# A change to a kernel

A Trainium2 kernel in raw Bass. Each change is traced through the code before it is run; then its result is given, and at the end why.

## The inputs

From the reference program:

~~~python
D_MODEL = 1024
BATCH = 1
SEQ = 2048
DEPTH = 1
DEC_BATCH = 8
DEC_SEQ = 4
PAST_LEN = 8192
PAGE_SIZE = 128
HEAD_DIM = 64
MIX_WIDTH = D_MODEL
N_HEADS_SB = (MIX_WIDTH // HEAD_DIM) // 2
N_HEADS_DIL = MIX_WIDTH // HEAD_DIM - N_HEADS_SB
W_SB = N_HEADS_SB * HEAD_DIM
W_DIL = N_HEADS_DIL * HEAD_DIM
DILATIONS = ((128, 1), (512, 4), (2048, 16))
W_MAX = max(w for w, _ in DILATIONS)
ROT_DIM = HEAD_DIM // 4
ROPE_THETA = 500000.0
Q_BLOCK = 128
PLE_DIM = 256
SB_BIAS_INIT = -8.0
EPS = 1e-6
kernel_name = "hymba_stickbreak_dilated_decoder_step"
_drawn_inputs = setup_inputs
def setup_inputs(seed: int = 0) -> dict:
    key = jax.random.key(seed)
    ks = jax.random.split(key, 24)
    f32 = jnp.float32
    n_pages = PAST_LEN // PAGE_SIZE
    n_used = DEC_BATCH * n_pages
    n_phys = n_used + max(1, n_used // 4)
    n_buf = min(W_MAX, PAST_LEN)
    nrm = lambda k, shp, sc=1.0: jax.random.normal(k, shp, f32) * sc
    page_table = jax.random.permutation(ks[0], n_phys)[:n_used].reshape(DEC_BATCH, n_pages).astype(jnp.int32)
    return {
        "x_prompt": nrm(ks[1], (BATCH, SEQ, D_MODEL)),
        "x_sample": nrm(ks[2], (DEC_BATCH, DEC_SEQ, D_MODEL)),
        "cache_k_sb": nrm(ks[3], (DEPTH, n_phys, PAGE_SIZE, N_HEADS_SB, HEAD_DIM)),
        "cache_v_sb": nrm(ks[4], (DEPTH, n_phys, PAGE_SIZE, N_HEADS_SB, HEAD_DIM)),
        "cache_k_win": nrm(ks[5], (DEPTH, DEC_BATCH, n_buf, N_HEADS_DIL, HEAD_DIM)),
        "cache_v_win": nrm(ks[6], (DEPTH, DEC_BATCH, n_buf, N_HEADS_DIL, HEAD_DIM)),
        "page_table": page_table,
        "p_prompt": nrm(ks[7], (DEPTH, BATCH, SEQ, PLE_DIM)),
        "p_sample": nrm(ks[8], (DEPTH, DEC_BATCH, DEC_SEQ, PLE_DIM)),
        "attn_norm": 1.0 + nrm(ks[9], (DEPTH, D_MODEL), 0.02),
        "w_in": nrm(ks[10], (DEPTH, D_MODEL, 4 * MIX_WIDTH), D_MODEL ** -0.5),
        "sb_bias": SB_BIAS_INIT + nrm(ks[18], (DEPTH, N_HEADS_SB), 0.1),
        "q_norm_dil": 1.0 + nrm(ks[11], (DEPTH, HEAD_DIM), 0.02),
        "k_norm_dil": 1.0 + nrm(ks[12], (DEPTH, HEAD_DIM), 0.02),
        "out_norm_sb": 1.0 + nrm(ks[13], (DEPTH, W_SB), 0.02),
        "out_norm_dil": 1.0 + nrm(ks[14], (DEPTH, W_DIL), 0.02),
        "w_out": nrm(ks[15], (DEPTH, MIX_WIDTH, D_MODEL), MIX_WIDTH ** -0.5),
        "w_ple": nrm(ks[16], (DEPTH, PLE_DIM, D_MODEL), PLE_DIM ** -0.5),
        "w_ple_gate": nrm(ks[17], (DEPTH, D_MODEL, D_MODEL), D_MODEL ** -0.5),
    }
def setup_inputs(seed=0):
    import zlib
    import numpy as np
    out = dict(_drawn_inputs(seed))
    spreads = {}
    factors = {'attn_norm': 2.82,
     'q_norm_dil': 8.0,
     'k_norm_dil': 3.121,
     'out_norm_sb': 8.0,
     'out_norm_dil': 8.0}
    for name, (base, spread) in spreads.items():
        noise = np.random.default_rng([zlib.crc32(name.encode()), seed]).standard_normal(out[name].shape)
        drawn = base * np.exp(spread * noise) if base else spread * noise
        out[name] = __import__('jax').numpy.asarray(drawn.astype(out[name].dtype))
    for name, factor in factors.items():
        out[name] = (out[name] * factor).astype(out[name].dtype)
    return out
~~~

## The kernel

This version passes the check below. Parts that the changes do not touch are left out, as marked.

~~~python
import math
import concourse.bass as bass
from concourse import mybir
from contextlib import ExitStack
F32 = mybir.dt.float32
F32R = mybir.dt.float32r
I32 = mybir.dt.int32
ALU = mybir.AluOpType
ACT = mybir.ActivationFunctionType
AX = mybir.AxisListType
P = 128
D = 1024
SEQ = 2048
DEC_B, DEC_S = 8, 4
NS = DEC_B * DEC_S
H, DH = 8, 64
W = H * DH
PAIRS = H // 2
# ... lines 19 to 22 left out
TILES = SEQ // P
KC = D // P
# ... lines 25 to 28 left out
class Mem:
# ... lines 30 to 40 left out
    def sem(self, name):
        self.used.append(self.nc.alloc_semaphore(name=f"{self.tag}_{name}"))
        return self.used[-1]
    def sems(self, name, n):
        return [self.sem(f"{name}{i}") for i in range(n)]
# ... lines 46 to 48 left out
        engine=mybir.EngineType.Activation, ins=[], outs=[]))
def flat(ap):
    n = len(ap.shape)
    if n == 5:
        return ap.rearrange("a b s h d -> (a b s) (h d)")
    return ap
def hold(eng, sem, value):
    eng.wait_ge(sem, value)
    if not isinstance(value, int):
        eng.sem_inc(TICK[0], 1)
TICK = [None]
def steps(eng, body):
    for item in (0, 1, 2):
        body(item, item % 2, item // 2)
    with eng.Fori(1, TILES // 2 - 1) as o:
        body(1 + 2 * o, 1, o)
        body(2 + 2 * o, 0, o + 1)
    for item in (TILES - 1, TILES):
        body(item, item % 2, item // 2)
def following(item, slot, use):
    return item + 1, 1 - slot, use + slot
def first(item):
# ... lines 71 to 83 stand in the diff
    C0 = half * GROUPS * W
    C1 = GROUPS * W
    QK_STEPS = 6
    ctx = ExitStack()
    with ctx:
# ... lines 89 to 103 left out
        else:
            x_in = m.sb("x_in", [P, 2, D])
            junk = m.sb("junk", [P, D])
            ident = m.sb("ident", [P, P])
            ps_T = m.ps("ps_T", [P, 2, 512])
        ps_G = m.ps("ps_G", [P, GROUPS, 512])
        w_loaded = m.sems("w_loaded", 4)
        w_hi_done = m.sem("w_hi_done")
        w_split = m.sem("w_split")
        consts = m.sem("consts")
        norm_loaded = m.sem("norm_loaded")
        mhalf_set = m.sem("mhalf_set")
        x_loaded = m.sems("x_loaded", 2)
        grp_done = m.sem("grp_done")
        evacuated = m.sem("evacuated")
        stored = [m.sems(f"stored{g}_", 2) for g in range(GROUPS)]
# ... lines 120 to 156 left out
        def loaded(eng, c):
            if c < AHEAD:
                eng.wait_ge(ahead_loaded[c], 16)
            else:
                eng.wait_ge(w_loaded[c % 4], 16 * ((c - AHEAD) // 4 + 1))
        def kept(item, slot):
            n = rows_of(item)
            by_chunk = "p (c r) -> p c r"
            hi, lo, scale = t["xT_hi"][bass.ts(item, P), :], t["xT_lo"][bass.ts(item, P), :], t["x_scale"][bass.ts(item, P), :]
# ... lines 166 to 170 left out
        def _(sp):
# ... lines 172 to 174 left out
            if not mixer_b:
                sp.dma_start(ident[:, :], t["ident"][:, :]).then_inc(consts, 16)
# ... lines 177 to 186 left out
            if mixer_b:
                for i, n in enumerate(("q_norm_dil", "k_norm_dil")):
                    sp.dma_start(g_qk[:, i, :], t[n][0:1, :].to_broadcast([P, DH])).then_inc(consts, 16)
                sp.dma_start(rope[:, :, :], t["rope"].rearrange("n p r -> p n r")).then_inc(consts, 16)
            def load(item, slot):
                n = rows_of(item)
                sp.dma_start(x_in[0:n, slot, :], x_p[bass.ts(item - 1, P), :]).then_inc(x_loaded[slot], 16)
            def body(item, slot, use):
# ... lines 195 to 201 stand in the diff
                                .then_inc(ahead_loaded[c], 16)
                if not last(item) and mixer_b:
# ... lines 204 to 233 left out
        def _(pool):
            nc.gpsimd.memset(mhalf[:, :], -0.5).then_inc(mhalf_set, 1)
            hold(pool, mhalf_set, 1)
            def rms(item, slot, use):
# ... lines 238 to 242 left out
                nc.gpsimd.tensor_scalar(stat[0:n, slot, 1:2], stat[0:n, slot, 0:1], 1.0 / D, EPS,
                                        ALU.mult, ALU.add).then_inc(mean_done, 1)
# ... lines 245 to 271 left out
        def _(dve):
            dve.wait_ge(norm_loaded, 16)
            def split(c):
                k, cols = c // 2, slice((c % 2) * D, (c % 2 + 1) * D)
# ... lines 276 to 279 left out
            def low_parts(item, slot, use):
# ... lines 281 to 283 left out
                for b in range(2):
                    dve.wait_ge(hi_done, 2 * item + b + 1)
                    src = ps_T[:, b, :].rearrange("p (c r) -> p c r", r=P)[:, :, 0:n]
# ... lines 287 to 331 left out
        def _(act):
            load_exp_ln_table(nc, act)
            act.wait_ge(norm_loaded, 16)
            def high_w(c):
                k, cols = c // 2, slice((c % 2) * D, (c % 2 + 1) * D)
# ... lines 337 to 339 left out
            def high_parts(item, slot, use):
# ... lines 341 to 346 left out
                for b in range(2):
                    act.wait_ge(x_turned, 2 * item + b + 1)
                    src = ps_T[:, b, :].rearrange("p (c r) -> p c r", r=P)[:, :, 0:n]
                    nc.scalar.activation(xT_hi[:, slot, 4 * b:4 * b + 4, 0:n], src, ACT.Copy).then_inc(hi_done, 1)
            def body(item, slot, use):
# ... lines 352 to 356 left out
                for g in range(GROUPS):
# ... lines 358 to 361 left out
                    nc.scalar.activation(out[0:n, slot, g * W:(g + 1) * W], ps_G[0:n, g, :], ACT.Copy,
                                         scale=stat[0:n, slot, r:r + 1]).then_inc(evacuated, 1)
# ... lines 364 to 380 left out
        def _(pe):
            def turn(item, slot, use):
# ... lines 383 to 392 left out
            def body(item, slot, use):
# ... lines 394 to 398 left out
                if first(item):
                    for k in range(KC):
                        pe.wait_ge(w_split, 2 * k + 2)
                        for g in range(GROUPS):
                            cols = slice(g * W, (g + 1) * W)
# ... lines 404 to 414 left out
                for g in range(GROUPS):
                    if not first(item):
                        pe.wait_ge(evacuated, GROUPS * item - GROUPS + g + 1)
                    for k in range(KC):
                        cols = slice(g * W, (g + 1) * W)
# ... lines 420 to 426 left out
                    if g == 1 and not last(item) and not mixer_b:
                        turn(*following(item, slot, use))
            if not mixer_b:
                pe.wait_ge(consts, 16)
                turn(0, 0, 0)
            steps(pe, body)
def stick_breaking_prompt(nc, t, held, pair_loaded, dil_qk_loaded):
    QT = 512 // P
    NQ = TILES // QT
    STEPS = []
    for Q in range(NQ):
        for s in range(QT * Q + QT):
# ... lines 439 to 445 stand in the diff
        return (g // NP,) + STEPS[g % NP]
    def first_col(g):
        p, Q, j, s = step(g)
        return max(0, j - QT * Q) * P
    def diagonal(g):
        p, Q, j, s = step(g)
        return j >= QT * Q
    def scaled_to(g):
# ... lines 454 to 480 stand in the diff
        ident = m.sb("ident", [P, P])
        ident_r = m.sb("ident_r", [P, P], F32R)
# ... lines 483 to 494 left out
        qk_in = held[:, :].rearrange("p (a n d) -> p a n d", a=2, d=P)
        v_all = m.sb("v_all", [P, TILES, W])
        T_hi = m.sb("T_hi", [P, 2, 2, SEQ], F32R)
        T_lo = m.sb("T_lo", [P, 2, 2, SEQ], F32R)
        el = m.sb("el", [P, 2, 2, 512])
        sp_ = m.sb("sp", [P, 2, 2, 512])
# ... lines 501 to 503 left out
        E = m.sb("E", [P, 3, 512])
        LE = m.sb("LE", [P, 2, 512])
        acc = m.sb("acc", [P, 2, 512])
        o_out = m.sb("o_out", [P, 2, TILES, P])
# ... lines 508 to 518 stand in the diff
        z_done = m.sem("z_done")
        exp_done = m.sem("exp_done")
        ln_done = m.sem("ln_done")
# ... lines 522 to 527 left out
        a_done = m.sem("a_done")
        av_done = m.sem("av_done")
        L_read = m.sem("L_read")
# ... lines 531 to 553 stand in the diff
            else:
# ... lines 555 to 581 stand in the diff
            nc.gpsimd.memset(lift[:, :], 0.0).then_inc(zeroed, 1)
            pool.wait_ge(zeroed, 2)
            for r in range(0, P, 32):
                nc.gpsimd.memset(lift[r:r + 1, :], 1.0).then_inc(zeroed, 1)
            def high(g):
                c, b = first_col(g), g % 2
                for h in range(2):
                    pool.wait_ge(sp_done, 2 * g + h + 1)
# ... lines 590 to 602 stand in the diff
            dve.wait_ge(zeroed, 6)
            nc.vector.tensor_copy(lift_r[:, :], lift[:, :]).then_inc(set_up, 1)
            nc.vector.tensor_scalar(later_r[:, :], suffix[:, 0, :], -NEG, None, ALU.mult).then_inc(set_up, 1)
            dve.wait_ge(set_up, 5)
            nc.vector.tensor_tensor(bias_lo[:, :], bias[:, :], bias_hi[:, :].bitcast(F32), ALU.subtract).then_inc(set_up, 1)
            dve.wait_ge(set_up, 6)
            for h in range(2):
                for n, part in enumerate((bias_hi, bias_lo)):
                    r = slice(h * DH + 32 * n, h * DH + 32 * n + 32)
                    nc.vector.tensor_copy(bias_at[r, :], part[r, h:H:2].bitcast(F32)).then_inc(set_up, 1)
            dve.wait_ge(set_up, 10)
            for h in range(2):
                nc.vector.tensor_copy(all_r[:, h, (1 - h) * DH:(2 - h) * DH], zeros[:, 0:DH]).then_inc(set_up, 1)
# ... lines 616 to 626 stand in the diff
                    dve.wait_ge(ln_done, g + 1)
                if g >= 2:
                    dve.wait_ge(lo_done, 2 * g + h - 3)
                nc.vector.scalar_tensor_tensor(out=sp_[:, b, h, c:512], in0=Z[:, z(g), h, c:512], scalar=LINEAR,
                                               in1=el[:, b, h, c:512], op0=ALU.max, op1=ALU.min).then_inc(sp_done, 1)
            def low(g, h):
                c, b = first_col(g), g % 2
                dve.wait_ge(hi_done, 2 * g + h + 1)
                nc.vector.tensor_tensor(sp_lo[:, b, h, c:512], sp_[:, b, h, c:512],
                                        sp_hi[:, b, h, c:512].bitcast(F32), ALU.subtract).then_inc(lo_done, 1)
            def scale(g):
                p, Q, j, s = step(g)
                c, c0 = first_col(g), 512 if s == 0 else first_col(g - 1)
                dve.wait_ge(av_done, g + 1)
                if s == 0 and NQ * p + Q >= 2:
                    dve.wait_ge(o_turned, NQ * p + Q - 1)
                if c < c0:
                    op = nc.vector.tensor_copy(acc[:, Q % 2, c:c0], L[:, c:c0])
                if c0 < 512:
                    dve.wait_ge(E_done, scaled_to(g))
                    op = nc.vector.tensor_tensor(LE[:, g % 2, c0:512], L[:, c0:512], E[:, g % 3, c0:512], ALU.mult)
                op.then_inc(L_read, 1)
            def add(g):
                p, Q, j, s = step(g)
                if s > 0:
                    c0 = first_col(g - 1)
                    dve.wait_ge(L_read, g + 1)
                    if scaled_to(g) > 1:
# ... lines 655 to 692 stand in the diff
                if g >= 2:
                    act.wait_ge(sp_done, 2 * g - 2)
                nc.scalar.activation(el[:, g % 2, :, c:512], Z[:, z(g), :, c:512], ACT.Exp).then_inc(exp_done, 1)
            def ln(g):
                c = first_col(g)
                act.wait_ge(exp_done, g + 1)
                nc.scalar.activation(el[:, g % 2, :, c:512], el[:, g % 2, :, c:512], ACT.Ln, bias=1.0).then_inc(ln_done, 1)
            def weights(g):
                c = first_col(g)
                act.wait_ge(sum_done, 2 * g + 2)
                if g >= 2:
                    act.wait_ge(av_done, g - 1)
                nc.scalar.activation(a[:, g % 2, :, c:512], Z[:, z(g), :, c:512], ACT.Exp).then_inc(a_done, 1)
            def left(g):
                c0 = first_col(g - 1)
                act.wait_ge(total_done, totals_to(g - 1))
# ... lines 709 to 750 stand in the diff
                    nc.tensor.matmul(Z[:, z(g), h, c:512], lift_r[r, :], bias_row[r, p, c:512], start=True, stop=False,
                                     skip_group_check=True)
                if diagonal(g):
                    for h in range(2):
                        nc.tensor.matmul(Z[:, z(g), h, c:c + P], ident_r[:, :], later_r[:, :], start=False, stop=False,
                                         skip_group_check=True)
                for n, (kt, qt) in enumerate(((T_hi, T_hi), (T_lo, T_hi), (T_hi, T_lo))):
                    for h in range(2):
                        r = slice(h * DH, (h + 1) * DH)
                        mm = nc.tensor.matmul(Z[:, z(g), h, c:512], kt[r, p % 2, 1, keys], qt[r, p % 2, 0, qs],
                                              start=False, stop=(n == 2), skip_group_check=True)
                        if n == 2:
# ... lines 763 to 768 stand in the diff
                                     stop=False, skip_group_check=True)
                for h in range(2):
                    pe.wait_ge(lo_done, 2 * g + h + 1)
                    nc.tensor.matmul(Z[:, z(g), h, c:512], suf_r[:, :], sp_lo[:, b, h, c:512], start=False,
                                          stop=True, skip_group_check=True).then_inc(sum_done, 1)
            def totals(g):
                c, b, (p, Q, j, s) = first_col(g), g % 2, step(g)
                if j == 0:
                    return
                if scaled_to(g) > 0:
                    pe.wait_ge(E_done, scaled_to(g))
                for n, part in enumerate((sp_hi, sp_lo)):
                    for h in range(2):
                        mm = nc.tensor.matmul(total[:, c:512], all_r[:, h, :], part[:, b, h, c:512],
                                              start=(s == 0 and n == 0 and h == 0), stop=(j == 1 and n == 1 and h == 1),
                                              skip_group_check=True)
                mm.then_inc(total_done, 1)
            def weigh(g):
                c, (p, Q, j, s) = first_col(g), step(g)
                if p == 0 and s == 0 and Q < 2:
                    pe.wait_ge(v_loaded[Q], 16)
                pe.wait_ge(a_done, g + 1)
                if g > 0:
                    pe.wait_ge(L_read, g)
                for h in range(2):
# ... lines 794 to 817 stand in the diff
        sp.dma_start(view[:, i, :, :], src.rearrange("(n p) c -> p n c", p=P)[:, :, p * P:(p + 1) * P]).then_inc(loaded, 16)
def paged_constants(held):
    C, views, at = H * DEC_S, {}, 0
    for name, rows, shape in (("ident", P, (P,)), ("own", P, (W,)), ("pick", P, (DEC_S,)), ("newer", P, (P,)),
# ... lines 822 to 824 left out
        view = held[0:rows, at:at + size]
        views[name] = view.rearrange("p (a b) -> p a b", a=shape[0]) if len(shape) == 2 else view
        at += size
    return views
def load_paged_constants(sp, t, held, loaded):
    v = paged_constants(held)
    sp.dma_start(v["qk_new"][:, 0, :], t["q_sb_s"]).then_inc(loaded, 16)
    sp.dma_start(v["qk_new"][:, 1, :], flat(t["k_sb_s"])).then_inc(loaded, 16)
    sp.dma_start(v["v_new"], flat(t["v_sb_s"])).then_inc(loaded, 16)
    for name, src in (("ident", "ident"), ("own", "own_head4"), ("pick", "pick4"), ("newer", "newer"), ("every", "every"),
                      ("spread", "spread"), ("fresh", "fresh")):
        sp.dma_start(v[name], t[src]).then_inc(loaded, 16)
    for c in range(P // DEC_S):
        h = c % H
        sp.dma_start(v["bias"][c * DEC_S:(c + 1) * DEC_S, :], t["sb_bias"][0:1, h:h + 1].to_broadcast([DEC_S, 1])) \
            .then_inc(loaded, 16)
def dilated_prompt(nc, t, held, dil_qk_loaded, paged_loaded):
    DILS = (1, 4, 16)
# ... lines 843 to 847 left out
    NI = len(ITEMS)
    G = NI * PAIRS
    FILLS = 8
    CLOSES = [br == 2 or x % 4 == 2 for br, x in ITEMS]
    GROUPS = sum(CLOSES)
# ... lines 853 to 880 left out
    with ctx:
        m = Mem(nc, ctx, "dil")
        ident = m.sb("ident", [P, P])
# ... lines 884 to 888 left out
        T_hi = m.sb("T_hi", [P, 2, 2, SEQ], F32R)
        T_lo = m.sb("T_lo", [P, 2, 2, SEQ], F32R)
# ... lines 891 to 896 left out
        o_out = m.sb("o_out", [P, 2, TILES, P])
        Z = m.ps("Z", [P, 4, 512])
        ps_T = m.ps("ps_T", [P, 2, 512])
        O = m.ps("O", [P, 512])
        OB = m.ps("OB", [P, 512])
        ident_loaded = m.sem("ident_loaded")
        masks_loaded = m.sem("masks_loaded")
        consts_r = m.sem("consts_r")
        v_loaded = m.sems("v_loaded", 2)
        qk_odd_loaded = m.sem("qk_odd_loaded")
        turned = m.sem("turned")
        turn_hi = m.sem("turn_hi")
        turn_lo = m.sem("turn_lo")
# ... lines 910 to 917 left out
        o_turned = m.sem("o_turned")
# ... lines 919 to 928 left out
        def _(sp):
            sp.dma_start(ident[:, :], t["ident"][:, :]).then_inc(ident_loaded, 16)
            def load_v(b):
                p, br = b // NB, b % NB
                cols, runs = slice(p * P, (p + 1) * P), TILES // DILS[br]
# ... lines 934 to 951 left out
        def _(pool):
            def store(b):
                p, br = b // NB, b % NB
                cols, runs = slice(p * P, (p + 1) * P), TILES // DILS[br]
# ... lines 956 to 971 left out
        def _(dve):
# ... lines 973 to 976 left out
            def low(p, f, src):
                dve.wait_ge(turn_hi, FILLS * p + f + 1)
                cols = slice((f % 4) * 512, (f % 4 + 1) * 512)
# ... lines 980 to 1005 left out
            def put_out(g):
                p, br, x = item(g)
                b, x4 = branch(g), x - x % 4
                dve.wait_ge(o_turned, group(g) + 1)
                dve.wait_ge(inv_done, group(g) + 1)
                if x4 == 0 and b >= 2:
                    dve.wait_ge(stored[b % 2], 2 * 16 * dmas_to(b - 2))
                nc.vector.tensor_tensor(o_out[:, b % 2, x4:x4 + 4, :].rearrange("p n (h d) -> p (n h) d", d=DH),
                                        OB[:, :].rearrange("p (n d) -> p n d", d=DH),
                                        inv[:, group(g) % 2, :, :].rearrange("p n h -> p (n h)").unsqueeze(2)
                                        .to_broadcast([P, 8, DH]), ALU.mult).then_inc(o_scaled, 1)
                if ends(g):
                    dve.wait_ge(ln_done, b + 1)
                    nc.vector.tensor_tensor(lse[:, b % 2, :, :], lse[:, b % 2, :, :], keep[:, b % 2, 0, :, :],
                                            ALU.subtract).then_inc(lse_done, 1)
# ... lines 1021 to 1035 left out
        def _(act):
            load_exp_ln_table(nc, act)
            def high(p, f, src):
                act.wait_ge(turned, FILLS * p + f + 1)
                nc.scalar.activation(T_hi[:, p % 2, f // 4, (f % 4) * 512:(f % 4 + 1) * 512], src, ACT.Copy).then_inc(turn_hi, 1)
# ... lines 1041 to 1045 left out
            def weights(g):
                p, br, x = item(g)
                b, nt = branch(g), count(g)
                w = 512 // nt
                for h in range(2):
                    act.wait_ge(max_done, 2 * g + h + 1)
                    if g >= 2:
                        act.wait_ge(pt_done[h], g - 1)
                    for n in range(nt):
                        cols = slice(n * w, (n + 1) * w)
                        e = nc.scalar.activation(sc[:, g % 2, h, cols], Z[:, 2 * (g % 2) + h, cols], ACT.Exp,
                                                 bias=keep[:, b % 2, 0, x + n, h:h + 1],
                                                 accum_out=keep[:, b % 2, 1, x + n, h:h + 1])
                    e.then_inc(exp_done, 1)
# ... lines 1060 to 1134 left out
            def turn_out(g):
                pe.wait_ge(oT_copied, group(g) + 1)
                for n in range(4):
                    tr = nc.tensor.transpose(OB[:, n * P:(n + 1) * P], oT[:, n * P:(n + 1) * P], ident[:, :])
                tr.then_inc(o_turned, 1)
# ... lines 1140 to 1168 left out
def stick_breaking_sample(nc, t, held, paged_loaded):
    C = H * DEC_S
    NC = 4
    GP = 4
# ... lines 1173 to 1176 left out
    RING = 2 * NC
    LANES = PAGE // GP
    GROUPS = PAGES // GP
    TB = 4
    ctx = ExitStack()
    with ctx:
        m = Mem(nc, ctx, "sbs")
        views = paged_constants(held)
        ident, own, pick, newer, every, spread, bias, fresh, qk_new, v_new = (
            views[n] for n in ("ident", "own", "pick", "newer", "every", "spread", "bias", "fresh", "qk_new", "v_new"))
        every_table = m.sb("every_table", [P, DEC_B * PAGES], I32)
        page_f = m.sb("page_f", [P, DEC_B * GROUPS])
        rows = m.sb("rows", [P, DEC_B * GROUPS], I32)
# ... lines 1190 to 1203 left out
        sp_ = m.sb("sp", [P, CK])
        S = m.sb("S", [P, CK])
# ... lines 1206 to 1212 left out
        Z = m.ps("Z", [P, 512])
        AT = m.ps("AT", [P, 512])
# ... lines 1215 to 1227 left out
        k_loaded = m.sems("k_loaded", RING)
        v_loaded = m.sems("v_loaded", RING)
# ... lines 1230 to 1242 left out
        a_done = m.sem("a_done")
# ... lines 1244 to 1419 left out
            def weights(n):
                act.wait_ge(arg_done, n + 1)
                nc.scalar.activation(a[:, :], a[:, :], ACT.Exp).then_inc(a_done, 1)
# ... lines 1423 to 1500 left out
            def weigh(n):
                b, s = n // NSB, n % NSB
                for j in range(NC):
                    q = NC * n + j
                    pe.wait_ge(v_loaded[q % RING], 16 * (q // RING + 1))
                pe.wait_ge(aT_copied, n + 1)
                if s == 0:
                    if b > 0:
                        pe.wait_ge(o_masked, b)
                    nc.tensor.matmul(O[0:C, :], aT_new[:, b, :], v_new[:, :], start=True, stop=False)
                for i in range(GP):
                    for j in range(NC):
                        mm = nc.tensor.matmul(O[j * C:(j + 1) * C, :], aT[:, i, j * C:(j + 1) * C], v_ring[:, (NC * n + j) % RING, i, :],
                                              start=(s == 0 and i == 0 and j > 0), stop=(s == NSB - 1 and i == GP - 1))
                mm.then_inc(av_done, 1)
# ... lines 1516 to 1553 left out
def dilated_sample(nc, t):
    C = H * DEC_S
    E = 4
    STEPS = DEC_B // E
    NA = 512 // P
# ... lines 1559 to 1561 left out
    with ctx:
        m = Mem(nc, ctx, "dls")
        ident = m.sb("ident", [P, P])
# ... lines 1565 to 1584 left out
        F = m.ps("F", [P, 512])
        O = m.ps("O", [P, 512])
        R = m.ps("R", [P, 512])
        consts = m.sem("consts")
# ... lines 1589 to 1593 left out
        k_loaded = m.sems("k_loaded", E)
        v_loaded = m.sems("v_loaded", 2)
        v_new_loaded = m.sem("v_new_loaded")
        turned = m.sem("turned")
# ... lines 1598 to 1676 left out
            def weights(st):
                dve.wait_ge(consts, 16 * 4)
                dve.wait_ge(scored, 2 * st + 2)
                if st > 0:
                    dve.wait_ge(p_turned, st)
                nc.vector.tensor_tensor(s[:, 0:1024], Sc[:, :, :].rearrange("p a c -> p (a c)"), mask[:, 0:1024], ALU.add)
                nc.vector.tensor_tensor(s[:, 1024:KEYS], F[:, 0:DEC_S], mask[:, 1024:KEYS], ALU.add).then_inc(masked, 1)
                dve.wait_ge(masked, st + 1)
                nc.vector.tensor_reduce(stat[:, st, 0:1], s[:, :], AX.X, ALU.max, negate=True).then_inc(max_done, 1)
                dve.wait_ge(exp_done, st + 1)
                nc.vector.tensor_tensor(s[:, :], s[:, :], count[:, :], ALU.mult).then_inc(counted, 1)
                dve.wait_ge(counted, st + 1)
                nc.vector.tensor_reduce(stat[:, st, 1:2], s[:, :], AX.X, ALU.add).then_inc(summed, 1)
                dve.wait_ge(summed, st + 1)
                nc.vector.reciprocal(stat[:, st, 2:3], stat[:, st, 1:2]).then_inc(inv_done, 1)
                dve.wait_ge(p_turned, st + 1)
                nc.vector.tensor_copy(pT[:, NA:NT, :], ps_T[:, 1, :].rearrange("p (n c) -> p n c", c=P)).then_inc(p_copied[1], 1)
# ... lines 1694 to 1795 left out
def merge(nc, t):
    PC = PLE // P
    N = TILES + 1
    ctx = ExitStack()
    with ctx:
# ... lines 1801 to 1821 left out
        ident = m.sb("ident", [P, P])
        T = m.ps("T", [P, 2, 512])
# ... lines 1824 to 1826 left out
        consts = m.sem("consts")
# ... lines 1828 to 2097 left out
            def high(i, hi, hi_done, turned):
                n = rows_of(i)
                for b in range(2):
                    act.wait_ge(turned, 2 * i + b + 1)
                    src = T[:, b, :].rearrange("p (c r) -> p c r", r=P)[:, :, 0:n]
                    nc.scalar.activation(hi[:, 4 * b:4 * b + 4, 0:n], src, ACT.Copy).then_inc(hi_done, 1)
# ... lines 2104 to 2235 left out
def build(nc, t):
# ... lines 2237 to 2243 left out
    with nc.semaphore("tick") as tick:
        TICK[0] = tick
        ahead_loaded = [nc.alloc_semaphore(name=f"ahead_loaded{c}") for c in range(4)]
        pair_loaded = [nc.alloc_semaphore(name=f"pair_loaded{x}") for x in range(4)]
        dil_qk_loaded = nc.alloc_semaphore(name="dil_qk_loaded")
        paged_loaded = nc.alloc_semaphore(name="paged_loaded")
        with nc.sbuf_tensor("held", [P, 2 * TILES * P], F32) as held:
# ... lines 2251 to 2279 left out
    before = np.where(k >= q, 0.0, NEG)
# ... lines 2281 to 2301 left out
    entry, new_tok = np.arange(NS)[None, None, :] // DEC_S, np.arange(NS)[None, None, :] % DEC_S
# ... lines 2303 to 2323 left out
~~~

## The check

Each version is built for the chip and then run in the instruction-level simulator with its race detector on. The run must end, and the outputs must be finite and agree with the reference within bounds. A version can fail by a data race, a semaphore race, a deadlock, NaN or inf, wrong values, a read of memory that it has not written, or a refusal by the build. The simulator fills memory that was never written with NaN and refuses most reads of bytes that still belong to an earlier tile. The race detector takes semaphore waits and drains, with what follows from them, as order. Queue order serves between TensorE's matmuls and transposes, except in the row-tile case below; on another engine it does not order a compute instruction's write after an earlier compute instruction's read, whatever the distance. It also counts as data races, when nothing orders them, two engines on one PSUM bank and 32-partition quadrant, reads included; two matmuls from different row tiles of one tiling mode into one bank and quadrant; and two Pool instructions in which different Q7 cores both read or both write the same 16 partitions, the cores being counted from each operand's start partition. A wait on an engine's compute instruction covers its earlier compute instructions. Most reads of SBUF or PSUM bytes last written under another tensor's name are refused, padding included.

## Change 1, to the kernel above

~~~diff
--- before.py
+++ after.py
@@ -71,13 +71,12 @@
     return isinstance(item, int) and item == 0
 def last(item):
     return isinstance(item, int) and item == TILES
-def load_prompt_pair(sp, t, held, p, loaded):
+def load_prompt_quarter(sp, t, held, p, Q, loaded):
     qk_in = held[:, :].rearrange("p (a n d) -> p a n d", a=2, d=P)
-    rows = [r.rearrange("(n p) c -> p n c", p=P) for r in (t["q_sb"], flat(t["k_sb_p"]))]
-    for n in range(2):
-        tiles = slice(n * TILES // 2, (n + 1) * TILES // 2)
-        for i in range(2):
-            sp.dma_start(qk_in[:, i, tiles, :], rows[i][:, tiles, p * P:(p + 1) * P]).then_inc(loaded[2 * i + n], 16)
+    tiles = slice(Q * TILES // 4, (Q + 1) * TILES // 4)
+    for i, src in enumerate((t["q_sb"], flat(t["k_sb_p"]))):
+        rows = src.rearrange("(n p) c -> p n c", p=P)
+        sp.dma_start(qk_in[:, i, tiles, :], rows[:, tiles, p * P:(p + 1) * P]).then_inc(loaded[Q], 16)
 def project(nc, t, half, held, ahead_loaded, pair_loaded):
     mixer_b = half == 1
     GROUPS = 4
@@ -195,7 +194,8 @@
                 n = rows_of(item)
                 if isinstance(item, int) and item == TILES - 1:
                     if mixer_b:
-                        load_prompt_pair(sp, t, held, 0, pair_loaded)
+                        for Q in range(4):
+                            load_prompt_quarter(sp, t, held, 0, Q, pair_loaded)
                     else:
                         for c in range(4):
                             sp.dma_start(next_rows[:, c, :], w_rows[:, c // 2, C1 + (c % 2) * D:C1 + (c % 2 + 1) * D]) \
@@ -439,7 +439,9 @@
             STEPS.append((Q, QT * Q + QT - 1 - s, s))
     NP = len(STEPS)
     G = NP * PAIRS
-    FILLS = 4
+    NALL = NQ * PAIRS
+    EARLY = 2
+    PIECES = 3
     ZS = 3
     LINEAR = 30.0
     def step(g):
@@ -454,27 +456,29 @@
         return g + 1 - NQ * (g // NP) - sum(x[2] == 0 for x in STEPS[:g % NP + 1])
     def totals_to(g):
         return g + 1 - NQ * (g // NP) - sum(x[1] == 0 for x in STEPS[:g % NP + 1])
-    def closing(p, Q):
-        return NP * p + max(n for n, x in enumerate(STEPS) if x[0] == Q)
-    FILL_AT = {}
-    for p in range(PAIRS):
-        for f in range(FILLS):
-            FILL_AT.setdefault(0 if p == 0 else NP * (p - 1) + 8 * (f + 1), []).append(("fill", p, f))
-    TURN_AT = {closing(p, Q) + 5: ("turn", p, Q) for p in range(PAIRS) for Q in range(NQ)}
-    SLOTS = []
-    for g in range(G):
-        SLOTS += FILL_AT.get(g, [])
-        if g in TURN_AT:
-            SLOTS.append(TURN_AT[g])
-        SLOTS.append(("step", g, None))
-    K = len(SLOTS)
-    SLOTS.append(("turn", PAIRS - 1, NQ - 1))
-    SLOT = {x: n % ZS for n, x in enumerate(SLOTS)}
-    TAKEN_FROM = {x: SLOTS[n - ZS] for n, x in enumerate(SLOTS) if n >= ZS}
+    def quarter(g):
+        return NQ * step(g)[0] + step(g)[1]
+    def closing(n):
+        return NP * (n // NQ) + max(i for i, x in enumerate(STEPS) if x[0] == n % NQ)
     def z(g):
-        return SLOT["step", g, None]
-    def entry(k):
-        return SLOTS[k] if 0 <= k < K else (None, None, None)
+        return g % ZS
+    def fills_to(n):
+        return min(n, EARLY) if n <= EARLY else EARLY + PIECES * (n - EARLY)
+    def fill_at(g):
+        p, Q, j, s = step(g)
+        n = quarter(g) + EARLY
+        if s >= PIECES or n >= NALL:
+            return None
+        t0 = QT * (n % NQ)
+        a, b = ((0, 1), (1, 3), (3, 4))[s]
+        return fills_to(n) + s, n // NQ, t0 + a, t0 + b
+    def fill_cols(g):
+        c = first_col(g)
+        p, piece_p, a, b = fill_at(g)
+        return slice(c - (b - a) * P, c)
+    def turn_at(g):
+        n = quarter(g) - EARLY
+        return n if step(g)[3] == 0 and n >= 0 else None
     ctx = ExitStack()
     with ctx:
         m = Mem(nc, ctx, "sbp")
@@ -508,11 +512,11 @@
         Z = m.ps("Z", [P, ZS, 2, 512])
         total = m.ps("total", [P, 512])
         L = m.ps("L", [P, 512])
+        ident_loaded = m.sem("ident_loaded")
         consts = m.sem("consts")
         zeroed = m.sem("zeroed")
         set_up = m.sem("set_up")
         v_loaded = m.sems("v_loaded", 2)
-        q_loaded, k_loaded = pair_loaded[0:2], pair_loaded[2:4]
         turned = m.sem("turned")
         turn_hi = m.sem("turn_hi")
         turn_lo = m.sem("turn_lo")
@@ -531,23 +535,16 @@
         acc_done = m.sem("acc_done")
         o_turned = m.sem("o_turned")
         o_copied = m.sem("o_copied")
-        o_stored = m.sem("o_stored")
-        q_rows = t["q_sb"].rearrange("(n p) c -> p n c", p=P)
-        k_rows = flat(t["k_sb_p"]).rearrange("(n p) c -> p n c", p=P)
+        o_stored = m.sems("o_stored", 2)
         v_rows = flat(t["v_sb_p"]).rearrange("(n p) c -> p n c", p=P)
         o_rows = t["o_sb"].rearrange("(n p) c -> p n c", p=P)
         block = ctx.enter_context(nc.Block())
-        def wait_free(eng, entry):
-            last_use = TAKEN_FROM.get(entry)
-            if last_use is None:
+        def wait_free(eng, g):
+            if g < ZS:
+                if g > 0:
+                    eng.wait_ge(turn_lo, g)
                 return
-            kind, x, y = last_use
-            if kind == "step":
-                eng.wait_ge(a_done, x + 1)
-            elif kind == "fill":
-                eng.wait_ge(turn_lo, FILLS * x + y + 1)
-            else:
-                eng.wait_ge(o_copied, NQ * x + y + 1)
+            eng.wait_ge(a_done, g - ZS + 1)
         def wait_split_read(eng, g):
             if step(g)[2] == 0:
                 eng.wait_ge(sum_done, 2 * g + 2)
@@ -555,27 +552,30 @@
                 eng.wait_ge(total_done, totals_to(g))
         @block.sync
         def _(sp):
-            sp.dma_start(ident[:, :], t["ident"][:, :]).then_inc(consts, 16)
+            sp.dma_start(ident[:, :], t["ident"][:, :]).then_inc(ident_loaded, 16)
             sp.dma_start(suffix[:, :, :], t["suffix"].rearrange("a p c -> p a c")).then_inc(consts, 16)
             sp.dma_start(bias[:, :], t["sb_bias"][0:1, :].to_broadcast([P, H])).then_inc(consts, 16)
-            for p in range(PAIRS):
-                if p > 0:
-                    sp.wait_ge(turned, FILLS * p)
-                    load_prompt_pair(sp, t, held, p, pair_loaded)
-                if p == 0:
-                    for n, tiles in enumerate((slice(0, QT), slice(QT, TILES))):
-                        sp.dma_start(v_all[:, tiles, :], v_rows[:, tiles, :]).then_inc(v_loaded[n], 16)
-                else:
-                    sp.wait_ge(o_copied, NQ * p)
-                    sp.dma_start(o_rows[:, :, (p - 1) * P:p * P], o_out[:, (p - 1) % 2, :, :]).then_inc(o_stored, 16)
-            sp.wait_ge(turned, FILLS * PAIRS)
-            load_dilated_qk(sp, t, held, 0, dil_qk_loaded)
+            for n, tiles in enumerate((slice(0, QT), slice(QT, TILES))):
+                sp.dma_start(v_all[:, tiles, :], v_rows[:, tiles, :]).then_inc(v_loaded[n], 16)
+            for n in range(NALL):
+                if n + NQ < NALL:
+                    sp.wait_ge(turned, fills_to(n + 1))
+                    load_prompt_quarter(sp, t, held, (n + NQ) // NQ, n % NQ, pair_loaded)
+                if n + NQ == NALL:
+                    sp.wait_ge(turned, fills_to(NALL))
+                    load_dilated_qk(sp, t, held, 0, dil_qk_loaded)
+                done = n - 2 * EARLY
+                if done >= 0 and done % NQ == NQ - 1:
+                    p = done // NQ
+                    sp.wait_ge(o_copied, done + 1)
+                    sp.dma_start(o_rows[:, :, p * P:(p + 1) * P], o_out[:, p % 2, :, :]).then_inc(o_stored[p % 2], 16)
             for Q in range(NQ):
                 sp.wait_ge(o_copied, NQ * (PAIRS - 1) + Q + 1)
                 tiles = slice(QT * Q, QT * Q + QT)
                 sp.dma_start(o_rows[:, tiles, (PAIRS - 1) * P:PAIRS * P],
-                             o_out[:, (PAIRS - 1) % 2, tiles, :]).then_inc(o_stored, 16)
-            sp.wait_ge(o_stored, 16 * (PAIRS - 1 + NQ))
+                             o_out[:, (PAIRS - 1) % 2, tiles, :]).then_inc(o_stored[(PAIRS - 1) % 2], 16)
+            sp.wait_ge(o_stored[0], 16 * (PAIRS // 2))
+            sp.wait_ge(o_stored[1], 16 * (PAIRS // 2 - 1 + NQ))
         @block.gpsimd
         def _(pool):
             nc.gpsimd.memset(zeros[:, :], 0.0).then_inc(zeroed, 1)
@@ -590,13 +590,12 @@
                     if g >= 2:
                         wait_split_read(pool, g - 2)
                     nc.gpsimd.tensor_copy(sp_hi[:, b, h, c:512], sp_[:, b, h, c:512]).then_inc(hi_done, 1)
-            for k in range(-2, K):
-                kind, g, _ = entry(k + 2)
-                if kind == "step":
-                    high(g)
+            for g in range(G):
+                high(g)
         @block.vector
         def _(dve):
-            dve.wait_ge(consts, 48)
+            dve.wait_ge(consts, 32)
+            dve.wait_ge(ident_loaded, 16)
             nc.vector.tensor_copy(suf_r[:, :], suffix[:, 0, :]).then_inc(set_up, 1)
             nc.vector.tensor_copy(bias_hi[:, :], bias[:, :]).then_inc(set_up, 1)
             nc.vector.tensor_copy(ident_r[:, :], ident[:, :]).then_inc(set_up, 1)
@@ -616,11 +615,17 @@
                 nc.vector.tensor_copy(all_r[:, h, h * DH:(h + 1) * DH], suffix[:, 1, 0:DH]).then_inc(set_up, 1)
             for p in range(PAIRS):
                 nc.vector.tensor_scalar(bias_row[:, p, :], zeros[:, :], bias_at[:, p:p + 1], None, ALU.add).then_inc(set_up, 1)
-            def fill(p, f):
-                dve.wait_ge(turn_hi, FILLS * p + f + 1)
-                cols = slice(f % 2 * 1024, f % 2 * 1024 + 1024)
-                nc.vector.tensor_tensor(T_lo[:, p % 2, f // 2, cols], Z[:, SLOT["fill", p, f], :, :].rearrange("p a b -> p (a b)"),
-                                        T_hi[:, p % 2, f // 2, cols].bitcast(F32), ALU.subtract).then_inc(turn_lo, 1)
+            def first_fill(n):
+                dve.wait_ge(turn_hi, n + 1)
+                cols = slice(n * 512, (n + 1) * 512)
+                nc.vector.tensor_tensor(T_lo[:, 0, :, cols], Z[:, n + 1, :, :], T_hi[:, 0, :, cols].bitcast(F32),
+                                        ALU.subtract).then_inc(turn_lo, 1)
+            def fill(g):
+                e, p, a, b = fill_at(g)
+                dve.wait_ge(turn_hi, e + 1)
+                cols = slice(a * P, b * P)
+                nc.vector.tensor_tensor(T_lo[:, p % 2, :, cols], Z[:, z(g), :, fill_cols(g)],
+                                        T_hi[:, p % 2, :, cols].bitcast(F32), ALU.subtract).then_inc(turn_lo, 1)
             def softplus(g, h):
                 c, b = first_col(g), g % 2
                 if h == 0:
@@ -655,38 +660,41 @@
                         dve.wait_ge(acc_done, scaled_to(g) - 1)
                     nc.vector.tensor_tensor(acc[:, Q % 2, c0:512], acc[:, Q % 2, c0:512], LE[:, g % 2, c0:512],
                                             ALU.add).then_inc(acc_done, 1)
-            for k in range(-2, K):
-                (kind, g, _), (new, x, y) = entry(k), entry(k + 2)
-                weighed = g - 1 if kind == "step" and g > 0 else None
-                if new == "fill":
-                    fill(x, y)
-                if new == "step":
+            for n in range(EARLY):
+                first_fill(n)
+            for k in range(-2, G):
+                x = k + 2
+                if x < G:
                     softplus(x, 0)
                     softplus(x, 1)
-                if weighed is not None:
-                    scale(weighed)
-                if new == "step":
+                    if fill_at(x) is not None:
+                        fill(x)
+                if k > 0:
+                    scale(k - 1)
+                if x < G:
                     low(x, 0)
                     low(x, 1)
-                if weighed is not None:
-                    add(weighed)
+                if k > 0:
+                    add(k - 1)
             scale(G - 1)
             add(G - 1)
         @block.scalar
         def _(act):
             load_exp_ln_table(nc, act)
-            def fill(p, f):
-                act.wait_ge(turned, FILLS * p + f + 1)
-                cols = slice(f % 2 * 1024, f % 2 * 1024 + 1024)
-                nc.scalar.activation(T_hi[:, p % 2, f // 2, cols], Z[:, SLOT["fill", p, f], :, :].rearrange("p a b -> p (a b)"),
-                                     ACT.Copy).then_inc(turn_hi, 1)
-            def put_out(p, Q):
-                act.wait_ge(o_turned, NQ * p + Q + 1)
+            def first_fill(n):
+                act.wait_ge(turned, n + 1)
+                nc.scalar.activation(T_hi[:, 0, :, n * 512:(n + 1) * 512], Z[:, n + 1, :, :], ACT.Copy).then_inc(turn_hi, 1)
+            def fill(g):
+                e, p, a, b = fill_at(g)
+                act.wait_ge(turned, e + 1)
+                nc.scalar.activation(T_hi[:, p % 2, :, a * P:b * P], Z[:, z(g), :, fill_cols(g)], ACT.Copy).then_inc(turn_hi, 1)
+            def put_out(n, slot):
+                p, Q = n // NQ, n % NQ
+                act.wait_ge(o_turned, n + 1)
                 if Q == 0 and p > 1:
-                    act.wait_ge(o_stored, 16 * (p - 1))
-                nc.scalar.activation(o_out[:, p % 2, QT * Q:QT * Q + QT, :],
-                                     Z[:, SLOT["turn", p, Q], 0, :].rearrange("p (n d) -> p n d", d=P),
-                                     ACT.Copy).then_inc(o_copied, 1)
+                    act.wait_ge(o_stored[p % 2], 16 * (p // 2))
+                nc.scalar.activation(o_out[:, p % 2, QT * Q:QT * Q + QT, :].rearrange("p (b n) d -> p b (n d)", b=2),
+                                     Z[:, slot, :, 0:2 * P], ACT.Copy).then_inc(o_copied, 1)
             def exp(g):
                 c = first_col(g)
                 act.wait_ge(z_done, 2 * g + 2)
@@ -709,42 +717,57 @@
                 if g >= 3:
                     act.wait_ge(L_read, g - 2)
                 nc.scalar.activation(E[:, g % 3, c0:512], total[:, c0:512], ACT.Exp).then_inc(E_done, 1)
-            for k in range(-2, K):
-                (kind, g, _), (new, x, y) = entry(k), entry(k + 2)
-                if new == "fill":
-                    fill(x, y)
-                if new == "turn":
-                    put_out(x, y)
-                if new == "step":
+            for n in range(EARLY):
+                first_fill(n)
+            for k in range(-2, G):
+                x = k + 2
+                if x < G:
                     exp(x)
-                if kind == "step":
-                    weights(g)
-                if new == "step":
+                    if turn_at(x) is not None:
+                        put_out(turn_at(x), z(x))
+                    if fill_at(x) is not None:
+                        fill(x)
+                if k >= 0:
+                    weights(k)
+                if x < G:
                     ln(x)
-                if kind == "step" and g + 1 < G and step(g + 1)[3] > 0:
-                    left(g + 1)
-            put_out(PAIRS - 1, NQ - 1)
+                if 0 <= k < G - 1 and step(k + 1)[3] > 0:
+                    left(k + 1)
+                if x == G:
+                    put_out(NALL - 2, z(G))
+            put_out(NALL - 1, z(G + 1))
         @block.tensor
         def _(pe):
-            def fill(p, f):
-                wait_free(pe, ("fill", p, f))
-                pe.wait_ge((q_loaded if f < 2 else k_loaded)[f % 2], 16 * p + 16)
-                for n in range(8):
-                    tr = nc.tensor.transpose(Z[:, SLOT["fill", p, f], n // 4, n % 4 * P:n % 4 * P + P],
-                                             qk_in[:, f // 2, 8 * (f % 2) + n, :], ident[:, :])
+            def first_fill(n):
+                pe.wait_ge(pair_loaded[n], 32)
+                for i in range(2):
+                    for x in range(QT):
+                        tr = nc.tensor.transpose(Z[:, n + 1, i, x * P:(x + 1) * P], qk_in[:, i, QT * n + x, :], ident[:, :])
                 tr.then_inc(turned, 1)
-            def turn_out(p, Q):
-                wait_free(pe, ("turn", p, Q))
-                pe.wait_ge(acc_done, scaled_to(closing(p, Q)))
-                for n in range(QT):
-                    tr = nc.tensor.transpose(Z[:, SLOT["turn", p, Q], 0, n * P:(n + 1) * P], acc[:, Q % 2, n * P:(n + 1) * P],
-                                             ident[:, :])
+            def fill(g):
+                e, p, a, b = fill_at(g)
+                pe.wait_ge(pair_loaded[a // QT], 32 * (p + 1))
+                at = fill_cols(g).start
+                for i in range(2):
+                    for x in range(a, b):
+                        c = at + (x - a) * P
+                        tr = nc.tensor.transpose(Z[:, z(g), i, c:c + P], qk_in[:, i, x, :], ident[:, :])
+                tr.then_inc(turned, 1)
+            def turn_out(n, slot):
+                pe.wait_ge(acc_done, scaled_to(closing(n)))
+                for x in range(QT):
+                    tr = nc.tensor.transpose(Z[:, slot, x // 2, x % 2 * P:(x % 2 + 1) * P],
+                                             acc[:, n % 2, x * P:(x + 1) * P], ident[:, :])
                 tr.then_inc(o_turned, 1)
             def score(g):
                 c, (p, Q, j, s) = first_col(g), step(g)
-                wait_free(pe, ("step", g, None))
-                if g % NP == 0:
-                    pe.wait_ge(turn_lo, FILLS * p + FILLS)
+                wait_free(pe, g)
+                if turn_at(g) is not None:
+                    turn_out(turn_at(g), z(g))
+                if fill_at(g) is not None:
+                    fill(g)
+                if s == 0:
+                    pe.wait_ge(turn_lo, fills_to(quarter(g) + 1))
                 keys, qs = slice(j * P, (j + 1) * P), slice(Q * 512 + c, Q * 512 + 512)
                 for h in range(2):
                     r = slice(h * DH, (h + 1) * DH)
@@ -763,6 +786,8 @@
                             mm.then_inc(z_done, 1)
             def sums(g):
                 c, b = first_col(g), g % 2
+                if fill_at(g) is not None:
+                    pe.wait_ge(turn_lo, fill_at(g)[0] + 1)
                 for h in range(2):
                     pe.wait_ge(hi_done, 2 * g + h + 1)
                     nc.tensor.matmul(Z[:, z(g), h, c:512], suf_r[:, :], sp_hi[:, b, h, c:512], start=False,
@@ -794,24 +819,25 @@
                     mm = nc.tensor.matmul(L[h * DH:(h + 1) * DH, c:512], v_all[:, j, p * P + h * DH:p * P + (h + 1) * DH],
                                           a[:, g % 2, h, c:512], start=True, stop=True, skip_group_check=True)
                 mm.then_inc(av_done, 1)
-            pe.wait_ge(consts, 48)
-            for k in range(-2, K):
-                (kind, g, _), (new, x, y) = entry(k), entry(k + 2)
-                if new == "fill":
-                    fill(x, y)
-                if new == "turn":
-                    turn_out(x, y)
-                if new == "step":
-                    if x == 0:
-                        pe.wait_ge(set_up, 14 + PAIRS)
+            pe.wait_ge(ident_loaded, 16)
+            for n in range(EARLY):
+                first_fill(n)
+            pe.wait_ge(set_up, 14 + PAIRS)
+            for k in range(-2, G):
+                x = k + 2
+                if x < G:
                     score(x)
-                if kind == "step":
-                    sums(g)
-                    totals(g)
-                    if g > 0:
-                        weigh(g - 1)
+                elif x == G:
+                    wait_free(pe, G)
+                    turn_out(NALL - 2, z(G))
+                if k >= 0:
+                    sums(k)
+                    totals(k)
+                    if k > 0:
+                        weigh(k - 1)
             weigh(G - 1)
-            turn_out(PAIRS - 1, NQ - 1)
+            wait_free(pe, G + 1)
+            turn_out(NALL - 1, z(G + 1))
 def load_dilated_qk(sp, t, buf, p, loaded):
     view = buf[:, :].rearrange("p (a n d) -> p a n d", a=2, d=P)
     for i, src in enumerate((t["q_dl"], flat(t["k_win_p"]))):
~~~

### Trace

1. Hunks in order.
- `load_prompt_quarter`: two DMAs (q, k) of 4 tiles into `qk_in`, both +16 on `loaded[Q]`.
- `project`: four quarter loads of pair 0.
- Constants: `NALL`=16, `EARLY`=2, `PIECES`=3.
- Schedule: `z(g)=g%3`, `fills_to`, `fill_at`, `fill_cols`, `turn_at` replace the slot table.
- New `ident_loaded`; `q_loaded`/`k_loaded` removed.
- `o_stored` becomes two semaphores; `wait_free` keeps only `turn_lo` and `a_done`.
- SP: quarter loads, stores per pair.
- Pool: plain loop.
- DVE, ACT, PE: `first_fill` in `Z` slots 1 and 2; `fill` and `turn_out` use the left columns of the step's own slot; `sums` waits on `turn_lo`; new loops.

2. Numbers. QT=4, NQ=4; quarters have 4, 8, 12, 16 steps, NP=40, G=160. `first_col` is 384, 256, 128 for s=0, 1, 2, then 0. `fill_cols`: s=0 gives 256:384, s=1 gives 0:256, s=2 gives 0:128. The turn at s=0 uses 0:256 of both banks; scores use c:512. The columns are disjoint, but all share the two banks of slot `z(g)`.

3. Counts. `fills_to`: 0, 1, 2, 5, 8, … `fills_to(16)`=44 = 2 first fills + 3·14. Quarter 0 fills n=2 with e=2, 3, 4, leaving `turned`=5=`fills_to(3)`. The last is n=15, e=41..43. `score` at s=0 waits `turn_lo >= fills_to(quarter+1)`, met by fills made two quarters earlier. `consts` has two DMAs, wait 32. The counts agree.

4. `pair_loaded[Q]`. Pair 0 brings 32; SP reloads quarter n%4 after `turned >= fills_to(n+1)`, which follows PE's wait for the earlier 32·(p+1). Both DMAs are needed for the value, so no other increment meets it. The dilated load waits for 44, after every read of `held`.

5. `o_stored`. SP stores pair p at done=3, 7, 11 (n=7, 11, 15), pair 3 by quarters. `[0]` ends at 32, `[1]` at 16+64=80; both final waits match. ACT waits 16 on `[0]` for p=2 and 16 on `[1]` for p=3; the next store on each follows that `put_out` through `o_copied`. Does SP block PE? At n=7 it waits `o_copied` 4 (turn in quarter 5), and the load at n=8 is needed in quarter 10. No cycle.

6. Written-bits. In `score`, `turn_out` and `fill` come before the `start=True` bias matmul, and no transpose enters that slot until step g+3. The Trainium skill, PSUM — Partial Sum Buffer, states that the first flag clears bits, not data, over the bank; the transposed columns therefore survive and the score group stays whole. The bias matmul writes all 128 partitions by the `Z[:, …]` slice.

7. Start-up slots. `first_fill(n)` uses slot n+1. `score(0)` uses slot 0; `score(1)` waits `turn_lo>=1`, `score(2)` waits `turn_lo>=2`; each follows DVE's read, which follows ACT's through `turn_hi`. Closed.

8. PE writes against readers in slot z(x). ACT runs `exp(x)` after `z_done 2x+2`, then `put_out` and `fill`, so all of `score(x)` is complete. DVE's `fill(x)` waits `turn_hi e+1`. `sums(x)` waits `turn_lo e+1`, hence after DVE's fill, ACT's fill and the earlier `put_out`. Where `fill_at` is None but a turn exists (quarters 14, 15: g=132, 144), `sums` waits `hi_done` ← `sp_done` ← `softplus`. The printed `dve.wait_ge(ln_done, g + 1)` under `if h == 0` follows `ln(x)`, issued on ACT after `put_out` and `fill`; a wait on it covers earlier ACT instructions.

9. ACT against DVE on one bank: does `softplus(x)` read `Z` while ACT's `fill(x)` or `put_out` does? The same page counts read against read as a collision. The hunk ends at `if h == 0:` on line 626 and line 627 is the `ln_done` wait, so it is taken at h=0 before both softplus ops. ACT order is `exp`, `put_out`, `fill`, `weights(k)`, `ln(x)`; the wait orders them. `weights(x)` waits `sum_done`, which follows `turn_lo`. Reuse at x+3 waits `a_done x+1`, after all of these.

10. `T_hi`/`T_lo` overwrite. Fill of n goes to buffer p%2, last read by pair p−2. For n=8 (pair 2, fill in quarter 6), pair 0 scores precede the transposes in PE order, and the wait on `turned` covers them. DVE's earlier read of those `T_hi` columns (its fill of n=0) precedes a PE `turn_lo` wait, hence `turned`. Closed.

11. `turn_out(n)` waits `acc_done >= scaled_to(closing(n))` inside `score(x)`. First case n=0: x=12, closing 3, value 3. `add(3)` comes in DVE trip k=4 and needs `weigh(3)` of PE trip 4; x=12 is trip 10. Later quarters are longer. No deadlock.

12. `acc` overwrite. `scale(g)` at s=0 waits `o_turned >= n−1` with n=quarter(g). Turn n−2 is issued in `score(g)` itself and raises the count to n−1, two trips before `weigh(g)`. For s=1..3 the copies into `acc` follow in DVE order after that wait. `acc[n%2]` equals `Q%2` since NQ is even.

13. Tail. `z(160)`=1; `wait_free(pe,160)` waits `a_done 158` (step 157, slot 1); turn 14 needs `acc_done` of step 143, long done. ACT's `put_out(14)` is in trip 158. Banks of slot 1 have no other user then: step 157's DVE reads precede `sums(157)`. `z(161)`=2 waits `a_done 159` (step 158, slot 2), then the last `add`. `o_turned` order: turns 0..13 in quarters 2..15, then 14, 15; waits n+1 match.

14. `put_out` shape. Output `p (b n) d -> p b (n d)` gives [128, 2, 256]; tile x sits in bank x//2 at column (x%2)·128, as `turn_out` writes. `o_out` tiles are contiguous, so the merge is legal. The fill reads `Z[:, z, :, cols]` across two banks in one instruction, [128,2,w] on both sides, q in bank 0 and k in bank 1, matching `T_hi[..., 0/1, ...]`. For s=1, tiles 1 and 2 land at 0 and 128.

15. Row tiles. Transposes use the full array; the bias matmuls use 64-row tiles into separate banks h, and follow transposes of another tiling mode, which the check's same-mode rule does not count. PE reads `ident` after `ident_loaded`; DVE waits for it too.

16. ACT write after read on `o_out`: the store's read is closed by `o_stored` at Q=0 for all four quarters. Semaphore allocation rises by two; the total is in lines left out.

17. Weighing. No count, cycle or unordered access was found. The riskiest new access is ACT's `fill`/`put_out` read of the step's own banks beside DVE's `softplus` and PE's `sums`; `dve.wait_ge(ln_done, g + 1)` and `pe.wait_ge(turn_lo, fill_at(g)[0] + 1)` close it. The forecast is a pass.

Verdict before the run: it passes the check (chance of passing: 80 in 100).

### Result

The version passed the check. It also gave the right result on a Trainium2 chip.

## Why change 1 passed

A near version failed with a data race:

~~~text
PsumBankConflict: PSUM bank conflict (core 0): DVE READ(sbp_Z) and the earlier Activation READ(sbp_Z) both use PSUM bank 0, partitions 0-31, and nothing orders them: the earlier instruction is Activation instruction #241 and engine DVE is only synchronized with Activation instructions through #240.
Prior Instruction I-6609 : ACT Activation wait:S[sbp_turned]>=3 out=[dt.float32r@sbp_T_hi_set+1024:[[8192, 128], [2048, 2], [1, 128]]] in=[dt.float32@sbp_Z_set+256:[[3072, 128], [512, 2], [1, 128]], 0, 1, 0] func=ActivationFunctionType.Copy  update:S[sbp_turn_hi]++1
[cut]
~~~

From that version to this one (the hunks that bear on the fault; 6 others are left out):

~~~diff
--- before.py
+++ after.py
@@ -728,4 +724,8 @@
                 if x < G:
                     exp(x)
+                    if turn_at(x) is not None:
+                        put_out(turn_at(x), z(x))
+                    if fill_at(x) is not None:
+                        fill(x)
                 if k >= 0:
                     weights(k)
@@ -734,8 +734,4 @@
                 if 0 <= k < G - 1 and step(k + 1)[3] > 0:
                     left(k + 1)
-                if x < G and turn_at(x) is not None:
-                    put_out(turn_at(x), z(x))
-                if x < G and fill_at(x) is not None:
-                    fill(x)
                 if x == G:
                     put_out(NALL - 2, z(G))
~~~

The riskiest place is the step's own `Z` slot. ACT's `fill(x)` and `put_out` now read its left columns while DVE's `softplus` reads `c:512` of the same two banks. The Trainium skill, PSUM — Partial Sum Buffer, states that two engines on one bank and quadrant collide, for reads and for disjoint columns too; the message applies the same rule.

The order in ACT's loop keeps it right: `exp(x)`, `put_out`, `fill(x)`, `weights(k)`, `ln(x)`. `dve.wait_ge(ln_done, g + 1)` waits on `ln`, and by the check's rule that covers ACT's earlier instructions.

The near version issued `put_out` and `fill(x)` after `ln(x)`. I-6609 is `fill(0)`: wait `turned>=3` (e=2), `Z` offset 256, width 128 (columns 256:384 of slot 0), `T_hi` offset 1024 (tile 8). DVE was synchronized only through #240, likely `ln(0)`, and the fill is #241. The DVE read is likely `softplus(0, 0)`.

Before the change the same `ln_done` wait stood, but fills and turns had slots of their own, handed over by `wait_free`.

PE's `sums` writes these banks too; `pe.wait_ge(turn_lo, fill_at(g)[0] + 1)` holds it behind both fills (removal alone not run).

The trace in hindsight. Step 9 decided it: ACT's `fill` and `put_out` precede `ln(x)`, which DVE waits on. The near version failed at that place.

Step 11, "Later quarters are longer", is false. The gap is quarter n+1, which has 8 steps for n=0 but 4 for n=3, 7, 11. For n=3, closing is 39, `add(39)` is in trip 40, and the turn at x=44 is in trip 42, so no deadlock follows.

Step 12, "two trips before `weigh(g)`", is false: `score(g)` is in trip g−2 and `weigh(g)` in trip g+1, three trips.

Step 16 left the semaphore total to left-out lines; the build settles it.

To carry over. When copies out of PSUM move into spare columns of a bank and 32-partition quadrant that another engine reads, check that each new ACT read is ordered with that engine's reads, for example by being issued before the ACT instruction the other engine waits on; disjoint columns do not separate them.
